# A change to a kernel

A Trainium2 kernel in raw Bass. Each change is traced through the code before it is run; then its result is given, and at the end why.

## The inputs

From the reference program:

~~~python
D_MODEL = 1024
BATCH = 1
SEQ = 512
DEPTH = 2
DEC_BATCH = 1
DEC_SEQ = 512
PAST_LEN = 128
GRID_W = 64
EPS = 1e-6
MLA_HEADS = 8
QK_NOPE = 64
QK_ROPE = 32
V_DIM = 64
Q_LORA = 256
KV_LORA = 256
ROPE_THETA = 10000.0
ATTN_BLOCK = 128
MLA_WIDTH = MLA_HEADS * V_DIM
NA_HEADS = 8
NA_DIM = 64
NA_WIN_H = 8
NA_WIN_W = 16
NA_WIDTH = NA_HEADS * NA_DIM
MIX0_WIDTH = MLA_WIDTH + NA_WIDTH
IN0_SIZES = (Q_LORA, KV_LORA, QK_ROPE, NA_WIDTH, NA_WIDTH, NA_WIDTH, MIX0_WIDTH)
IN0_WIDTH = sum(IN0_SIZES)
ML_HEADS = 4
ML_INNER = 2 * D_MODEL
ML_DIM = ML_INNER // ML_HEADS
ML_CONV = 5
QKV_BLOCK = 4
QKV_NB = ML_INNER // QKV_BLOCK
ML_CHUNK = 128
N_EVEN = (DEPTH + 1) // 2
N_ODD = DEPTH // 2
kernel_name = 'hybrid_mla_natten_mlstm_encoder'
~~~

The reference program's inputs, by name, type and shape:

~~~text
x_prompt: float32 [1, 512, 1024]
x_sample: float32 [1, 512, 1024]
c_prompt: float32 [1, 1024]
c_sample: float32 [1, 1024]
g_norm: float32 [2, 1024]
w_ada: float32 [2, 1024, 3072]
b_ada: float32 [2, 3072]
g_final: float32 [1024]
w_in0: float32 [1, 1024, 3104]
g_qlat: float32 [1, 256]
g_kvlat: float32 [1, 256]
w_uq: float32 [1, 256, 768]
w_ukv: float32 [1, 256, 1024]
na_rpb: float32 [1, 8, 15, 31]
w_out0: float32 [1, 1024, 1024]
w_in1: float32 [1, 1024, 4096]
conv_w: float32 [1, 5, 2048]
conv_b: float32 [1, 2048]
w_q: float32 [1, 512, 4, 4]
w_k: float32 [1, 512, 4, 4]
w_v: float32 [1, 512, 4, 4]
w_gate: float32 [1, 6144, 16]
b_gate: float32 [1, 16]
g_mh: float32 [1, 2048]
skip: float32 [1, 2048]
w_out1: float32 [1, 2048, 1024]
~~~

## The kernel

This version passes the check below. Parts that the changes do not touch are left out, as marked.

~~~python
import concourse.bass as bass
from concourse import mybir
F32 = mybir.dt.float32
F32R = mybir.dt.float32r
ALU = mybir.AluOpType
ACT = mybir.ActivationFunctionType
AX = mybir.AxisListType
P = 128
D = 1024
T = 512
G = 2
DC = D // P
TM = T // P
EPS = 1e-6
# ... lines 15 to 36 left out
for _n, _w in (("ident", P), ("perm", P), ("ones", P), ("cos", T), ("sin", T), ("dmf", P), ("dmb", P),
               ("sel", 8 * P), ("band", GRID_W), ("blk", 32), ("mf", 1), ("mb", 1), ("eps", 1), ("one", 1), ("mhalf", 1)):
# ... lines 39 to 47 left out
def trunk(nc, xs, vec_srcs, w_ada, w_in0, w_uq, w_ukv, rpb, w_out0, w_in1, w_q, w_k, w_v, w_gate, b_gate,
          w_out1, const_in, out):
    rpb_pad = nc.dram_tensor("rpb_pad", (HEADS * RPB_R, PADW), F32, kind="Internal").ap()
    sems = {}
    def sem(name):
        if name not in sems:
            sems[name] = nc.alloc_semaphore(name)
        return sems[name]
    free = [0]
    nc.alloc_sbuf_tensor("arena", [P, 53200], F32)
    arena_at = nc.sbuf_base - 4 * 53200
    def take(n, at=None):
        lo = free[0] if at is None else at
        if at is None:
            free[0] += (n + 7) // 8 * 8
        assert lo + n <= 53200, (lo, n)
        return nc.alloc_sbuf_tensor_at(f"at_{lo}_{n}", [P, n], F32, offset=arena_at + 4 * lo)[:, :]
    def chunks(ap, w):
        return ap.rearrange("p (c w) -> p c w", w=w)
    def take_r(name, n, at=None):
        lo = free[0] if at is None else at
        if at is None:
            free[0] += n
        assert lo + n <= 53200, (name, lo, n)
        return nc.alloc_sbuf_tensor_at(name, [P, n], F32R, offset=arena_at + 4 * lo)[:, :]
    const = take(CONST_W)
    def cst(name, rows=P):
        a, b = CONST[name]
        return const[0:rows, a:b]
    ident = cst("ident")
# ... lines 78 to 83 stand in the diff
    Gt = chunks(take(IC * P), P)
    BDv = chunks(take(IC * P), P)
    Weff = chunks(take(2 * IC * 40), 40)
    xT = chunks(take(DC * T), T)
    htmp = chunks(take(2 * T), T)
    rstd = take(T)
    warm = take(1)
    whi = take_r("w_hi", PAIRS * DC * P).rearrange("p (s k n) -> p s k n", s=PAIRS, k=DC)
    wlo = take_r("w_lo", PAIRS * DC * P).rearrange("p (s k n) -> p s k n", s=PAIRS, k=DC)
    wring = take(SLOTS * DC * P).rearrange("p (s k n) -> p s k n", s=SLOTS, k=DC)
    acc = take(T)
    LAYER = free[0]
    def at_layer():
        free[0] = LAYER
    at_layer()
    rowsA, rowsB = take(P), take(P)
    siluc = take(DC * G)
    padt = take(PADW)
    rpbt = take(32)
    Araw = take(3 * 64).rearrange("p (w c i) -> p w c i", w=3, i=4)
    X = take(3 * IC * P).rearrange("p (w c m) -> p w c m", w=3, m=P)
# ... lines 105 to 110 stand in the diff
    lat = chunks(take(4 * T), T)
    kr = take(T)
    Pt = chunks(take(3 * T, at=LAYER), T)
# ... lines 114 to 120 stand in the diff
    nak = chunks(take(4 * T), T)
    nav = chunks(take(4 * T), T)
    k_lo = free[0]
    kcat = chunks(take(8 * T), T)
    vmla = chunks(take(4 * T), T)
    nmx = take(64)
    rsum = take(64)
    rinv = take(64)
    q_lo = free[0]
    qcat = chunks(take(8 * T), T)
    otok = chunks(take(4 * D), D)
    sg0 = chunks(take(2 * T, at=LAYER), T)
# ... lines 133 to 141 stand in the diff
    qpe = chunks(take(2 * T, at=o_lo + 6 * T), T)
    def pair(name, hi_at, lo_at, n=DC):
        return (chunks(take_r(name + "_hi", n * T, at=hi_at), T), chunks(take_r(name + "_lo", n * T, at=lo_at), T))
    h_A = pair("h_a", k_lo, o_lo)
    h_D = pair("h_d", n_lo, n_lo + DC * T)
    o_D = pair("o_d", n_lo + 2 * DC * T, q_lo)
    assert n_lo + 3 * DC * T <= q_lo
    at_layer()
    xm = chunks(take(IC * T), T)
    xc = chunks(take(IC * T), T)
    L1 = free[0]
    sq1 = chunks(take(2 * T), T)
    lnv1 = take(T)
    utmp = chunks(take(2 * T), T)
    yconv = chunks(take(2 * T), T)
    sg1 = chunks(take(2 * T), T)
    h_E = pair("h_e", free[0], free[0] + DC * T)
    u_H = pair("u_h", LAYER, LAYER + IC * T, n=IC)
    assert free[0] + 2 * DC * T <= 53200
    free[0] = L1
    Vt = chunks(take(4 * T), T)
    kk = chunks(take(4 * T), T)
    Pd = take(2 * 1280)
    Dm = chunks(take(4 * T), T)
    Mm = chunks(take(2 * T), T)
    nf = take(T)
    hs = chunks(take(4 * T), T)
    denr = take(T)
    mrow = take(T)
    cols = take(64).rearrange("p (m k r) -> p m k r", m=4, k=2)
    den = take(8)
    bnst = take(4 * 6)
    mv = take(8).rearrange("p (m k) -> p m k", k=2)
    hrs = take(4)
    hln = take(4)
    free[0] = L1
    g_rows = [take(T, at=L1 + T * (8 + n)) for n in range(14)]
    yst = chunks(take(4 * D, at=LAYER), D)
    PS = [nc.alloc_psum_tensor(f"ps{n}", [P, T], F32) for n in range(8)]
    def ps(n):
        return PS[n][:, :]
    def va(name, n=0):
        return vecA[:, VA[name][0] + n:VA[name][0] + n + 1]
    def vb(name, n=0):
        return vecB[:, VB[name][0] + n:VB[name][0] + n + 1]
    ADA = 2 * DC
    with nc.Block() as block:
        @block.sync
        def _(sp):
            sp.dma_start(const, const_in[:, :]).then_inc(sem("p_const"), 16)
            for k, (tile, row, src) in enumerate(vec_srcs):
                t = rowsA if tile == 0 else rowsB
# ... lines 194 to 206 stand in the diff
                pool.dma_start(Araw[:, w], src.rearrange("(c n) o i -> (n o) c i", n=32)).then_inc(sem("p_raw"), 16)
            pool.dma_start(wg, w_gate.rearrange("(c p) n -> p c n", p=P)).then_inc(sem("p_wg"), 16)
            for k, off in ((0, 0), (1, 4)):
                for d in range(2):
                    pool.dma_start(bif[4 * d:4 * d + 4, k:k + 1],
                                   b_gate[8 * d + off:8 * d + off + 4].rearrange("(n a) -> n a", a=1))\
                        .then_inc(sem("p_bg"), 16)
            pool.memset(padt[0:120, :], 0.0).then_inc(sem("p_pad0"), 1)
            pool.wait_ge(sem("p_pad0"), 1)
            lo = GRID_W - WIN_W
            pool.dma_start(rpbt[0:120, 0:RPB_C], rpb).then_inc(sem("p_rpb"), 16)
            pool.wait_ge(sem("p_rpb"), 16)
            pool.tensor_copy(padt[0:120, lo:lo + RPB_C], rpbt[0:120, 0:RPB_C][:, ::-1]).then_inc(sem("p_pad"), 1)
            pool.wait_ge(sem("p_pad"), 1)
# ... lines 221 to 226 stand in the diff
                dve.wait_ge(sem("p_ada_used"), DC * (l + 1))
                if l:
                    dve.wait_ge(sem("p_modT"), 1)
                for n in range(6):
                    dve.tensor_copy(modrow[0:G, n * T:(n + 1) * T], ps(2 + n)[32 * (n % 4):32 * (n % 4) + G]).then_inc(sem("p_modrow"), 1)
            def mod_columns(dve, l):
                dve.wait_ge(sem("p_modT"), l + 1)
                lo = VA["bada"][0] + 24 * l
                dve.tensor_tensor(mod[:, l], ps(l)[:, 0:48].rearrange("p (c g) -> p c g", g=G),
                                  vecA[:, lo:lo + 24].unsqueeze(2).to_broadcast([P, 24, G]), ALU.add)\
                    .then_inc(sem("p_mod"), 1)
            dve.memset(rowsA, 0.0).then_inc(sem("p_zero"), 1)
            dve.memset(rowsB, 0.0).then_inc(sem("p_zero"), 1)
            dve.wait_ge(sem("p_vecT"), 1)
            dve.tensor_copy(vecA, ps(0)[:, 0:P]).then_inc(sem("p_vec"), 1)
            dve.tensor_copy(vecB, ps(0)[:, P:2 * P]).then_inc(sem("p_vec"), 1)
            dve.wait_ge(sem("p_raw"), 48)
            blk = cst("blk").unsqueeze(2).to_broadcast([P, 32, 4])
            for w in range(3):
                for c in range(IC):
                    a = Araw[:, w, c, :].unsqueeze(1).to_broadcast([P, 32, 4])
                    dve.tensor_tensor(X[:, w, c, :].rearrange("p (n i) -> p n i", i=4), a, blk, ALU.mult)\
                        .then_inc(sem("p_X"), 1)
            dve.memset(Weff.rearrange("p c x -> p (c x)"), 0.0).then_inc(sem("p_weff0"), 1)
            mod_rows(dve, 0)
            mod_columns(dve, 0)
            dve.wait_ge(sem("p_weff0"), 1)
            for c in range(IC):
                dve.wait_ge(sem("p_fold"), c + 1)
                dve.tensor_copy(Gt[:, c], ps(c % 2)[:, 0:P]).then_inc(sem("p_folded"), 1)
                dve.tensor_copy(BDv[:, c], ps(c % 2)[:, P:2 * P]).then_inc(sem("p_folded"), 1)
                for k in range(2):
                    dve.tensor_copy(Weff[:, 2 * c:2 * c + 2, 32 * k:32 * k + 8].rearrange("p a (d j) -> p a d j", d=2),
                                    ps(c % 2)[:, 2 * P:2 * P + 32].rearrange("p (a d k j) -> p a d k j", a=2, d=2, k=2)
                                    [:, :, :, k, :]).then_inc(sem("p_folded"), 1)
            mod_rows(dve, 1)
            mod_columns(dve, 1)
            dve.wait_ge(sem("p_mod"), 2)
            lo = VA["gn"][0]
            for l in range(2):
                for g in range(G):
                    dve.scalar_tensor_tensor(scl[:, l, :, g], mod[:, l, DC:2 * DC, g], 1.0,
                                             vecA[:, lo + 8 * l:lo + 8 * l + 8], ALU.add, ALU.mult)\
                        .then_inc(sem("p_mod"), 1)
        @block.scalar
        def _(act):
# ... lines 273 to 278 stand in the diff
                pe.wait_ge(sem("p_silu"), 1)
                if l:
                    pe.wait_ge(sem("p_modrow"), 6)
                for k in range(DC):
                    b = DC * l + k
                    pe.wait_ge(sem(f"p_w{b % 4}"), 16 * (b // 4 + 1))
                    for n in range(6):
                        lo = 32 * (n % 4)
                        last = pe.matmul(ps(2 + n)[lo:lo + G], siluc[:, G * k:G * k + G], ada_w[:, b % 4, n * T:(n + 1) * T],
                                         start=(k == 0), stop=(k == DC - 1))
                    last.then_inc(sem("p_ada_used"), 1)
                    if between:
                        for c in range(IC // DC * k, IC // DC * (k + 1)):
                            between(c)
            def fold(c):
                if c == 0:
                    pe.wait_ge(sem("p_mod"), 1)
                    pe.wait_ge(sem("p_wg"), 16)
                    pe.wait_ge(sem("p_X"), 48)
                if c >= 2:
                    pe.wait_ge(sem("p_folded"), 4 * (c - 1))
                b = ps(c % 2)
                pe.matmul(b[:, 0:P], X[:, 1, c], X[:, 0, c], start=True, stop=True)
                pe.transpose(b[:, P:2 * P], X[:, 2, c], ident)
                pe.matmul(b[:, 2 * P:2 * P + 16], X[:, 0, c], wg[:, c], start=True, stop=False)
                pe.matmul(b[:, 2 * P:2 * P + 16], X[:, 1, c], wg[:, IC + c], start=False, stop=True)
                pe.matmul(b[:, 2 * P + 16:2 * P + 32], X[:, 2, c], wg[:, 2 * IC + c], start=True, stop=True)\
                    .then_inc(sem("p_fold"), 1)
            def ada_T(l):
                pe.wait_ge(sem("p_modrow"), 6 * (l + 1))
                for c in range(3 * DC):
                    at = G * c
                    last = pe.transpose(ps(l)[:, at:at + G], modrow[0:G, c * P:(c + 1) * P], ident[0:G, 0:G])
# ... lines 312 to 314 left out
            pe.transpose(ps(0)[:, 0:P], rowsA, ident)
            pe.transpose(ps(0)[:, P:2 * P], rowsB, ident).then_inc(sem("p_vecT"), 1)
# ... lines 317 to 321 left out
    prologue_sems = set(sems) | {"x_in"}
    def w_src(b):
# ... lines 324 to 338 left out
            return cut(w_in1, INNER + (b - B_Z) * P)
        j, half = divmod(b - B_OUT1, 2)
        return cut(w_out1[half * D:(half + 1) * D, :], j * P)
    streamed = [0]
    def stream_weights(sp, consumed_to):
        while streamed[0] < min(consumed_to + PAIRS + SLOTS, B_END):
            b = streamed[0]
            if b >= SLOTS:
                sp.wait_ge(sem("w_lo"), b - SLOTS + 1)
            sp.dma_start(wring[:, b % SLOTS], w_src(b)).then_inc(sem(f"w_in{b % SLOTS}"), 16)
            streamed[0] += 1
    def act_split(act, b):
        if b >= B_END:
            return
        act.wait_ge(sem(f"w_in{b % SLOTS}"), 16 * (b // SLOTS + 1))
        if b >= PAIRS:
            act.wait_ge(sem("blk_done"), b - PAIRS + 1)
        act.activation(whi[:, b % PAIRS], wring[:, b % SLOTS], ACT.Copy).then_inc(sem("w_hi"), 1)
    def dve_split(dve, b):
        if b >= B_END:
            return
        dve.wait_ge(sem("w_hi"), b + 1)
        dve.tensor_tensor(wlo[:, b % PAIRS], wring[:, b % SLOTS], whi[:, b % PAIRS].bitcast(F32), ALU.subtract)\
            .then_inc(sem("w_lo"), 1)
    def three(pe, o, stationary, moving, first, final):
        pe.matmul(o, stationary[0], moving[0], start=first, stop=False)
        pe.matmul(o, stationary[0], moving[1], start=False, stop=False)
# ... lines 366 to 372 stand in the diff
                pool.wait_ge(sem("sq_added"), DC * (n - 1) + c)
                pool.tensor_tensor(acc, acc, sqb[:, c % 2], ALU.add).then_inc(sem("sq_added"), 1)
    def pe_mean_square(pe, n, bank):
        pe.wait_ge(sem("sq_added"), DC * n)
# ... lines 377 to 389 stand in the diff
                    .then_inc(sem("h_scaled"), 1)
# ... lines 391 to 400 stand in the diff
        pe.wait_ge(sem("w_lo"), b + 1)
        for k in range(DC):
            if h_use is not None:
                pe.wait_ge(sem("h_lo"), DC * h_use + k + 1)
            last = three(pe, out_ap, (whi[:, b % PAIRS, k], wlo[:, b % PAIRS, k]), (src[0][:, k], src[1][:, k]),
                         k == 0, k == DC - 1)
        last.then_inc(sem("blk_done"), 1)
    with nc.Fori(0, G) as g:
        with nc.Block() as block:
            @block.sync
            def _(sp):
                for k in range(2):
                    for dst, w, a, e in ((uq[:, k, 0:512], w_uq, 0, NOPE), (uq[:, k, 512:768], w_uq, NOPE, QK),
                                         (ukv[:, k, 0:512], w_ukv, 0, NOPE), (ukv[:, k, 512:1024], w_ukv, NOPE, NOPE + VD)):
                        src = w[k * P:(k + 1) * P, :].rearrange("p (h d) -> p h d", h=HEADS)[:, :, a:e]
                        sp.dma_start(dst.rearrange("p (h d) -> p h d", h=HEADS), src).then_inc(sem("up_in"), 16)
                stream_weights(sp, B_GATE)
            @block.tensor
# ... lines 419 to 435 stand in the diff
                    for m in range(TM):
                        last = pe.transpose(ps(7 if c % 2 else 4)[:, m * P:(m + 1) * P],
                                            navT[:, c % 2, m * P:(m + 1) * P], ident)
                    last.then_inc(sem("nav_full"), 1)
                for b in range(B_GATE):
                    if b == B_NAQK + 4:
                        for n in range(2):
                            pe.wait_ge(sem("lat_sq"), 2 * (n + 1))
# ... lines 444 to 450 stand in the diff
                    pe_project(pe, b, ps(b % 4), h_A, h_use=0 if b == 0 else None)
                token_major(B_KR - 1)
            def evacuate(copy, b):
                src = ps(b % 4)
                if b < B_NAQK:
                    return copy(lat[:, b], src, 1.0)
                if b < B_NAQK + 4:
                    return copy(naq[:, b - B_NAQK], src, NA_D ** -0.5)
                if b < B_NAV:
                    return copy(nak[:, b - B_NAQK - 4], src, 1.0)
                if b < B_KR:
                    return copy(navT[:, (b - B_NAV) % 2], src, 1.0)
                return copy(kr[0:32, :], src[0:32], 1.0)
            def evacuate_nav(eng, copy, b):
                c = b - B_NAV
                eng.wait_ge(sem("nav_full"), c + 1)
                copy(nav[:, :, c * P:(c + 1) * P], chunks(ps(7 if c % 2 else 4), P), 1.0)\
                    .then_inc(sem("nav_dve" if b % 2 else "nav_act"), 1)
            def dve_copy(o, i, s):
                return nc.vector.tensor_scalar(o, i, s, None, ALU.mult)
            def act_copy(o, i, s):
                return nc.scalar.activation(o, i, ACT.Copy, scale=s)
            @block.vector
            def _(dve):
                dve.tensor_copy(modg.rearrange("p l c -> p (l c)"),
# ... lines 476 to 489 stand in the diff
                        dve_split(dve, b + PAIRS)
                        continue
                    if b == B_NAV + 3:
                        for n, rs in enumerate((lrs[:, 0], lrs[:, 1])):
                            dve.wait_ge(sem("lat_rstd"), n + 1)
                            for c in range(2):
                                dve.scalar_tensor_tensor(lat[:, 2 * n + c], lat[:, 2 * n + c],
                                                         va("gkv" if n else "gq", c), rs, ALU.mult, ALU.mult)\
                                    .then_inc(sem("lat_ready"), 1)
                    dve.wait_ge(sem("blk_done"), b + 1)
                    if b == B_NAV + 3:
                        evacuate_nav(dve, dve_copy, b - 2)
# ... lines 502 to 518 stand in the diff
                        continue
                    if b == B_NAQK + 2:
                        for c in range(4):
                            act.wait_ge(sem("a_ev_dve" if c % 2 else "a_ev_act"), c // 2 + 1)
                            act.activation(lsq[:, c], lat[:, c], ACT.Square).then_inc(sem("lat_sq"), 1)
                    if b == B_NAV:
                        for n in range(2):
                            act.wait_ge(sem("lat_ms"), n + 1)
                            act.activation(lnl[:, n], ps(5 + n), ACT.Ln, bias=cst("eps"), scale=1.0 / LAT)\
                                .then_inc(sem("lat_ln"), 1)
                        for n in range(2):
                            act.wait_ge(sem("lat_ln"), n + 1)
                            act.activation(lrs[:, n], lnl[:, n], ACT.Exp, scale=-0.5).then_inc(sem("lat_rstd"), 1)
                    act.wait_ge(sem("blk_done"), b + 1)
                    if b >= B_NAV + 2:
                        evacuate_nav(act, act_copy, b - 2)
                    evacuate(act_copy, b).then_inc(sem("a_ev_act"), 1)
                    act_split(act, b + PAIRS)
        QS = QK ** -0.5
        J_KR, J_QPE, J_QN, J_QR, J_KN, J_V, J_END = 0, 1, 3, 7, 9, 13, 17
        with nc.Block() as block:
            def b_bank(n):
                return ps(n % 8)
            @block.scalar
            def _(act):
                for n in range(2):
                    act.wait_ge(sem("b_full"), J_QPE + n + 1)
                    act.activation(qpe[:, n], b_bank(J_QPE + n), ACT.Copy, scale=QS).then_inc(sem("b_act"), 1)
                for p in range(4):
                    act.wait_ge(sem("b_full"), J_QN + p + 1)
                    for e in range(2):
                        act.activation(qcat[0:64, 2 * p + e], b_bank(J_QN + p)[64 * e:64 * e + 64], ACT.Copy, scale=QS)\
                            .then_inc(sem("b_act"), 1)
                act.wait_ge(sem("b_kpe"), 1)
                for h in range(1, HEADS):
                    act.activation(kcat[64:96, h], kcat[64:96, 0], ACT.Copy).then_inc(sem("b_kpes"), 1)
            @block.vector
            def _(dve):
                dve.wait_ge(sem("b_full"), J_KR + 1)
                dve.tensor_tensor(t1[0:32, 2], b_bank(J_KR)[0:32], cst("sin", 32), ALU.mult).then_inc(sem("b_t1"), 1)
                dve.wait_ge(sem("b_t1"), 1)
                dve.wait_ge(sem("b_t0"), 1)
                dve.tensor_tensor(kcat[64:96, 0], t0[0:32, 2], t1[0:32, 2], ALU.add).then_inc(sem("b_kpe"), 1)
                for k in range(2):
                    dve.wait_ge(sem("b_full"), J_QR + k + 1)
                    dve.tensor_tensor(t1[:, k], b_bank(J_QR + k), cst("sin"), ALU.mult).then_inc(sem("b_t1"), 1)
                for h in range(HEADS):
# ... lines 566 to 568 left out
                    dve.tensor_tensor(qcat[64:96, h], t0[lo:lo + 32, k], t1[lo:lo + 32, k], ALU.add)\
# ... lines 570 to 579 left out
            def _(pool):
                pool.tensor_tensor(t0[0:32, 2], kr[0:32, :], cst("cos", 32), ALU.mult).then_inc(sem("b_t0"), 1)
                for k in range(2):
                    pool.wait_ge(sem("b_act"), k + 1)
                    pool.tensor_tensor(t0[:, k], qpe[:, k], cst("cos"), ALU.mult).then_inc(sem("b_t0"), 1)
            @block.sync
            def _(sp):
                sp.sem_clear(sem("x_in"))
                stream_weights(sp, B_GATE)
            @block.tensor
            def _(pe):
                pe.wait_ge(sem("up_in"), 128)
                perm0 = CONST["perm"][0]
                for n in range(J_END):
# ... lines 594 to 604 left out
                    elif J_QR <= n < J_KN:
                        pe.wait_ge(sem("b_act"), n - J_QR + 1)
                        last = pe.matmul(o, cst("perm"), qpe[:, n - J_QR], start=True, stop=True)
# ... lines 608 to 622 left out
        with nc.Block() as block:
# ... lines 624 to 626 left out
            def _(sp):
                for h in range(HEADS):
                    if h >= 2:
                        sp.wait_ge(sem("c_bias"), TM * (h - 1))
                    for rr in range(2):
                        src = bass.AP(tensor=rpb_pad.tensor, offset=h * RPB_R * PADW + (1 - rr) * PADW,
                                      ap=[[1, GRID_W], [PADW, BANDS], [1, GRID_W]])
                        sp.dma_start(T2[64 * rr:64 * rr + 64, h % 2].rearrange("p (e k) -> p e k", k=GRID_W), src)\
                            .then_inc(sem(f"t2_in{h % 2}"), 16)
                stream_weights(sp, B_GATE)
            @block.gpsimd
            def _(pool):
                band = cst("band").unsqueeze(1).to_broadcast([P, BANDS, GRID_W])
                for h in range(HEADS):
                    pool.wait_ge(sem(f"t2_in{h % 2}"), 32 * (h // 2 + 1))
                    t = T2[:, h % 2].rearrange("p (e k) -> p e k", k=GRID_W)
                    pool.tensor_tensor(t, t, band, ALU.add).then_inc(sem("t2_ready"), 1)
            @block.tensor
            def _(pe):
                for i in range(UN + LV):
                    if i < UN:
                        u, m = divmod(i, TM)
# ... lines 649 to 658 left out
                    if LT <= i < UN + LT:
# ... lines 660 to 663 left out
                        for s in range(TM):
                            last = pe.transpose(ps(2 + j % 2)[:, s * P:(s + 1) * P], Pt[:, j % 3, s * P:(s + 1) * P], ident)
                        last.then_inc(sem("c_t"), 1)
                    if i >= LV:
                        j = i - LV
                        u, m = divmod(j, TM)
# ... lines 670 to 679 left out
            def _(dve):
                for i in range(UN + LV):
                    if i < UN:
                        u, m = divmod(i, TM)
                        dve.wait_ge(sem("c_s"), i + 1)
                        src = ps(SB[i % 4])
                        if u >= HEADS:
# ... lines 687 to 694 left out
                            dve.tensor_tensor(chunks(sb[:, i % 2], GRID_W), chunks(src, GRID_W), bias, ALU.add)\
# ... lines 696 to 699 left out
                    if i >= LV:
                        j = i - LV
                        u, m = divmod(j, TM)
# ... lines 703 to 706 left out
                        dve.tensor_scalar(otok[:, m, u * VD:(u + 1) * VD], ps(4 + j % 2)[:, 0:VD], rinv[:, j:j + 1],
                                          None, ALU.mult).then_inc(sem("c_o"), 1)
            @block.scalar
            def _(act):
                for i in range(UN + LT):
                    if i < UN:
# ... lines 713 to 716 left out
                        act.activation(Pt[:, i % 3], src, ACT.Exp, bias=nmx[:, i:i + 1],
                                       accum_out=rsum[:, i:i + 1]).then_inc(sem("c_exp"), 1)
                    if i >= LT:
# ... lines 720 to 723 left out
                        act.activation(PT[:, j % 2], ps(2 + j % 2), ACT.Copy).then_inc(sem("c_ptc"), 1)
        def residual(n, b0, kblocks, src, l, sqb, pe_ready):
# ... lines 726 to 739 left out
            def on_dve(dve):
                for j in range(DC):
# ... lines 742 to 744 left out
                    dve.scalar_tensor_tensor(xT[:, j], ps(4 + j % 4), modg[:, l, 16 + j:17 + j], xT[:, j],
                                             ALU.mult, ALU.add).then_inc(sem("x_upd"), 1)
            def on_act(act):
                for j in range(DC):
# ... lines 749 to 753 left out
                    act.activation(sqb[:, j % 2], xT[:, j], ACT.Square).then_inc(sem("sq_done"), 1)
            return on_pe, on_dve, on_act
        with nc.Block() as block:
            d_pe, d_dve, d_act = residual(1, B_OUT0, 1, o_D, 0, sq, lambda pe: pe.wait_ge(sem("d_o"), DC))
            @block.sync
            def _(sp):
                stream_weights(sp, B_XM)
            @block.gpsimd
            def _(pool):
                pool_squares(pool, 1, sq)
            @block.tensor
            def _(pe):
                for c in range(DC):
                    if c >= 2:
                        pe.wait_ge(sem("d_tmp"), c - 1)
                    for m in range(TM):
                        pe.transpose(ps(c % 2)[:, m * P:(m + 1) * P], otok[:, m, c * P:(c + 1) * P], ident)
# ... lines 771 to 773 left out
            def _(act):
                act_h(act, 1, 0, h_D)
                for c in range(DC):
# ... lines 777 to 780 left out
                    act.activation(o_D[0][:, c], otmp[:, c % 2], ACT.Copy).then_inc(sem("d_hi"), 1)
                d_act(act)
            @block.vector
            def _(dve):
                dve_h(dve, 1, 0, h_D)
                for c in range(DC):
# ... lines 787 to 789 left out
                    dve.tensor_tensor(otmp[:, c % 2], ps(c % 2), sg0[:, c % 2], ALU.mult).then_inc(sem("d_tmp"), 1)
# ... lines 791 to 803 left out
        def act_up(act):
            act_rstd(act, 1, 0, lnv1)
            act_h(act, 2, 1, h_E)
            for c in range(IC + 1):
                if c < IC:
                    act.wait_ge(sem("blk_done"), B_XM + c + 1)
                    act.activation(xm[:, c], ps(E_BANK + c % 3), ACT.Copy).then_inc(sem("e_xm"), 1)
# ... lines 811 to 815 left out
        def dve_up(dve):
            dve.wait_ge(sem("rstd_done"), 2)
            dve_h(dve, 2, 1, h_E)
            for c in range(IC):
# ... lines 820 to 823 left out
                dve.tensor_scalar(y, src, vb("convw", 2 * IC + c), None, ALU.mult).then_inc(sem("e_conv"), 1)
                for n, t in enumerate((0, 1, 3, 4)):
# ... lines 826 to 828 left out
                    dve.scalar_tensor_tensor(y[:, lo:hi], src[:, lo + d:hi + d], vb("convw", t * IC + c),
                                             y[:, lo:hi], ALU.mult, ALU.add).then_inc(sem("e_conv"), 1)
# ... lines 831 to 839 left out
        def pe_gate_columns(pe):
            pe.wait_ge(sem("f_fl"), 1)
            for m in range(TM):
                pe.transpose(ps(3)[:, 16 * m:16 * m + 8], gA[:, m * P:(m + 1) * P], ident[0:8, 0:8])
                last = pe.transpose(ps(3)[:, 16 * m + 8:16 * m + 16], gFl[:, m * P:(m + 1) * P], ident[0:8, 0:8])
            last.then_inc(sem("f_cols"), 1)
            pe.wait_ge(sem("f_colc"), 1)
        def act_gates(act):
# ... lines 848 to 850 left out
            act.activation(gL, gE, ACT.Ln, bias=cst("one", 8)).then_inc(sem("f_act"), 1)
# ... lines 852 to 854 left out
        def dve_gates(dve, meanwhile):
# ... lines 856 to 860 left out
            def blend(o, fwd, bwd):
                link(dve.tensor_scalar(o, fwd, cst("mf", 8), None, ALU.mult))
                link(dve.scalar_tensor_tensor(o, bwd, cst("mb", 8), o, ALU.mult, ALU.add))
            dve.memset(gOnes, 1.0)
            dve.wait_ge(sem("f_pre"), 1)
            link(dve.tensor_scalar(gF, ps(GATE_BANK)[32:40], bif[0:8, 1:2], None, ALU.add))
            dve.scalar_tensor_tensor(gE, gF, -1.0, gF, ALU.mult, ALU.max).then_inc(sem("f_abs"), 1)
            dve.tensor_scalar(gI, ps(GATE_BANK)[0:8], bif[0:8, 0:1], None, ALU.add).then_inc(sem("f_gI"), 1)
# ... lines 869 to 872 left out
            dve.tensor_tensor_scan(gBf, gOnes, gLF, 0.0, ALU.mult, ALU.add)
            link(dve.tensor_tensor_scan(gBr[:, ::-1], gOnes, gLF[:, ::-1], 0.0, ALU.mult, ALU.add))
            blend(gB, gBf, gBr)
            link(dve.tensor_tensor(gA, gI, gB, ALU.subtract))
            dve.tensor_tensor_scan(gMf, gOnes, gA, 0.0, ALU.mult, ALU.max)
            link(dve.tensor_tensor_scan(gMr[:, ::-1], gOnes, gA[:, ::-1], 0.0, ALU.mult, ALU.max))
            blend(mrow[0:8, :], gMf, gMr)
            dve.tensor_tensor(gBM, gB, mrow[0:8, :], ALU.add).then_inc(sem("f_bm"), 1)
# ... lines 881 to 888 left out
        with nc.Block() as block:
            @block.sync
            def _(sp):
                stream_weights(sp, B_Z)
            @block.gpsimd
            def _(pool):
                for h in range(ML_H):
                    pool.wait_ge(sem("g_s"), 4 * h + 4)
                    for c in range(HC):
                        n = h * HC + c
                        pool.tensor_scalar(xc[:, n], xc[:, n], vb("skip", n), None, ALU.mult)\
                            .then_inc(sem("g_skx"), 1)
                    pool.wait_ge(sem("g_mv"), 4 * h + 4)
                    pool.tensor_scalar(hln, mv[:, :, 1], cst("eps"), None, ALU.add).then_inc(sem("g_ln"), 1)
                    pool.wait_ge(sem("g_ln"), h + 1)
                    pool.tensor_tensor(hrs, hln, cst("mhalf").to_broadcast([P, TM]), ALU.pow).then_inc(sem("g_rs"), 1)
            @block.tensor
            def _(pe):
# ... lines 907 to 956 left out
                def values(h):
# ... lines 958 to 965 left out
                    for n in range(TM):
                        for d in range(2):
                            j = n if d == 0 else TM - 1 - n
                            lo, hi = span(d, j)
                            last = pe.matmul(ps(2 + d)[32 * d:32 * d + 1, lo:hi], cst("ones")[:, 0:1], Pw(d, j),
                                             start=(n == 0), stop=(n == TM - 1))
                    last.then_inc(sem("g_denr"), 1)
                    for m in range(TM):
# ... lines 974 to 978 left out
                        if m == 0:
                            pe.wait_ge(sem("g_denc"), 2 * h + 2)
                            for d in range(2):
                                for k in range(TM):
                                    last = pe.transpose(ps(2 + d)[:, k:k + 1], denr[32 * d:32 * d + 1, k * P:(k + 1) * P],
                                                        cst("ones")[32 * d:32 * d + 1, 0:1])
                            last.then_inc(sem("g_denf"), 1)
                def back(h):
                    pe.wait_ge(sem("g_hn"), 4 * h + 4)
                    for c in range(HC):
# ... lines 989 to 993 left out
                        for m in range(TM):
                            last = pe.transpose(ps(c % 2)[:, m * P:(m + 1) * P], hs[:, m, c * P:(c + 1) * P], ident)
# ... lines 996 to 1009 left out
            def _(act):
                def copy_v(h):
                    for m in range(4):
# ... lines 1013 to 1015 left out
                        act.activation(Vt[:, m], ps(m % 2), ACT.Copy).then_inc(sem("g_v"), 1)
# ... lines 1017 to 1020 left out
                for h in range(ML_H):
# ... lines 1022 to 1037 left out
                    for m in range(TM):
# ... lines 1039 to 1041 left out
                        act.activation(nf, ps(4 + 2 * (m % 2)), ACT.Copy, scale=den[:, m:m + 1]).then_inc(sem("g_nf"), 1)
# ... lines 1043 to 1045 left out
            def _(dve):
# ... lines 1047 to 1057 left out
                def maxima(h):
                    dve.wait_ge(sem("g_mf"), h + 1)
                    for d in range(2):
                        mask = cst("dmb" if d else "dmf").unsqueeze(1).to_broadcast([P, TM, P])
                        dve.tensor_tensor(chunks(Mm[:, d], P), chunks(ps(2 + d), P), mask, ALU.add)\
# ... lines 1063 to 1066 left out
                for h in range(ML_H):
                    nD = 14 * h
                    for j in range(TM):
# ... lines 1070 to 1072 left out
                        for d in range(2):
                            lo, hi = span(d, j)
                            dve.scalar_tensor_tensor(Pw(d, j), ps(4 + j)[:, lo:hi], ML_D ** -0.5,
                                                     Dm[:, 2 * (j % 2) + d, lo:hi], ALU.mult, ALU.mult)\
# ... lines 1077 to 1083 left out
                    for d in range(2):
                        dd = den[:, TM * d:TM * d + TM]
                        link(dve.scalar_tensor_tensor(dd, ps(2 + d)[:, 0:TM], -1.0, cols[:, :, 1, 4 * d + h],
                                                      ALU.mult, ALU.max))
# ... lines 1088 to 1090 left out
                    for m in range(TM):
# ... lines 1092 to 1094 left out
                        dve.scalar_tensor_tensor(hs[:, m], ps(4 + 2 * (m % 2) + 1), den[:, 4 + m:5 + m], nf,
                                                 ALU.mult, ALU.add).then_inc(sem("g_hs"), 1)
# ... lines 1097 to 1101 left out
                    for m in range(TM):
                        dve.tensor_scalar(hs[:, m], hs[:, m], mv[:, m, 0:1], hrs[:, m:m + 1], ALU.subtract, ALU.mult)\
# ... lines 1104 to 1107 left out
                    for c in range(HC):
# ... lines 1109 to 1111 left out
                        dve.scalar_tensor_tensor(xm[:, n], ps(c % 2), vb("gmh", n), xc[:, n], ALU.mult, ALU.add)\
                            .then_inc(sem("g_u"), 1)
        with nc.Block() as block:
            h_pe, h_dve, h_act = residual(2, B_OUT1, 2, u_H, 1, sq1, lambda pe: pe.wait_ge(sem("h_u"), IC))
            @block.sync
            def _(sp):
                stream_weights(sp, B_END)
                sp.wait_ge(sem("blk_done"), B_OUT1)
                for m in range(TM):
                    sp.dma_start(xin[:, m], xs[G - 1, m * P:(m + 1) * P, :]).then_inc(sem("x_in"), 16)
# ... lines 1122 to 1132 left out
            def _(act):
                act_h(act, 3, 1, h_E)
                for c in range(IC):
# ... lines 1136 to 1139 left out
                    act.activation(u_H[0][:, c], utmp[:, c % 2], ACT.Copy).then_inc(sem("h_uhi"), 1)
                h_act(act)
            @block.vector
            def _(dve):
                dve_h(dve, 3, 1, h_E)
                for c in range(IC):
# ... lines 1146 to 1148 left out
                    dve.tensor_tensor(utmp[:, c % 2], xm[:, c], sg1[:, c % 2], ALU.mult).then_inc(sem("h_tmp"), 1)
# ... lines 1150 to 1154 left out
        with nc.Block() as block:
            @block.scalar
            def _(act):
                act_rstd(act, 2, 0, lnv1)
                for n in range(0, 8, 2):
                    act.wait_ge(sem("i_full"), n + 1)
                    act.activation(yst[:, n // 2, 0:T], ps(1 + n % 4), ACT.Copy).then_inc(sem("i_ev_act"), 1)
            @block.vector
            def _(dve):
                dve.wait_ge(sem("rstd_done"), 3)
                for c in range(DC):
                    dve.scalar_tensor_tensor(xT[:, c], xT[:, c], va("gfin", c), rstd, ALU.mult, ALU.mult)\
                        .then_inc(sem("y_scaled"), 1)
                for n in range(1, 8, 2):
                    dve.wait_ge(sem("i_full"), n + 1)
                    dve.tensor_copy(yst[:, n // 2, T:D], ps(1 + n % 4)).then_inc(sem("i_ev_dve"), 1)
            @block.tensor
            def _(pe):
                for n in range(8):
# ... lines 1174 to 1177 left out
                    m, half = divmod(n, 2)
                    for c in range(4):
                        last = pe.transpose(ps(1 + n % 4)[:, c * P:(c + 1) * P], xT[:, 4 * half + c, m * P:(m + 1) * P], ident)
                    last.then_inc(sem("i_full"), 1)
            @block.sync
            def _(sp):
                for m in range(TM):
                    sp.wait_ge(sem("i_ev_act"), m + 1)
                    sp.wait_ge(sem("i_ev_dve"), m + 1)
                    sp.dma_start(out[bass.ds(g, 1), m * P:(m + 1) * P, :].rearrange("a p d -> p (a d)"), yst[:, m])\
                        .then_inc(sem("y_out"), 16)
                sp.wait_ge(sem("y_out"), 16 * TM)
                sp.wait_ge(sem("x_in"), 16 * TM)
# ... lines 1191 to 1194 left out
def constants():
# ... lines 1196 to 1200 left out
    put("ident", np.eye(P))
# ... lines 1202 to 1207 left out
    put("ones", 1.0)
# ... lines 1209 to 1225 left out
    put("eps", EPS)
    put("one", 1.0)
    put("mhalf", -0.5)
    return c
def kernel(**inputs):
# ... lines 1231 to 1234 left out
    arrays = {
        "xs": np.stack([a["x_prompt"][0], a["x_sample"][0]]),
# ... lines 1237 to 1248 left out
    out = nc.dram_tensor("out", (G, T, D), F32, kind="ExternalOutput").ap()
# ... lines 1250 to 1253 left out
    trunk(nc, t["xs"], rows, t["w_ada"], t["w_in0"], t["w_uq"], t["w_ukv"], t["rpb"], t["w_out0"], t["w_in1"],
# ... lines 1255 to 1258 left out
~~~

## The check

Each version is built for the chip and then run in the instruction-level simulator with its race detector on. The run must end, and the outputs must be finite and agree with the reference within bounds. A version can fail by a data race, a semaphore race, a deadlock, NaN or inf, wrong values, a read of memory that it has not written, or a refusal by the build. The simulator fills memory that was never written with NaN and refuses most reads of bytes that still belong to an earlier tile. The race detector takes semaphore waits and drains, with what follows from them, as order. Queue order serves between TensorE's matmuls and transposes, except in the row-tile case below; on another engine it does not order a compute instruction's write after an earlier compute instruction's read, whatever the distance. It also counts as data races, when nothing orders them, two engines on one PSUM bank and 32-partition quadrant, reads included; two matmuls from different row tiles of one tiling mode into one bank and quadrant; and two Pool instructions in which different Q7 cores both read or both write the same 16 partitions, the cores being counted from each operand's start partition. A wait on an engine's compute instruction covers its earlier compute instructions. Most reads of SBUF or PSUM bytes last written under another tensor's name are refused, padding included.

## Change 1, to the kernel above

~~~diff
--- before.py
+++ after.py
@@ -78,6 +78,8 @@
     vecA, vecB = take(P), take(P)
     mod = take(2 * 24 * G).rearrange("p (l c g) -> p l c g", l=2, g=G)
     scl = take(2 * DC * G).rearrange("p (l c g) -> p l c g", l=2, g=G)
+    rsx = take(TM * G).rearrange("p (m g) -> p m g", g=G)
+    rsg = take(TM)
     modg = take(2 * 24).rearrange("p (l c) -> p l c", l=2)
     sclg = take(2 * DC).rearrange("p (l c) -> p l c", l=2)
     bif = take(2)
@@ -105,6 +107,10 @@
     wg = chunks(take(3 * IC * 16), 16)
     ada_w = chunks(take(4 * 3 * D), 3 * D)
     modrow = take(3 * D)
+    x1 = chunks(take(D), D)
+    xsq = htmp.rearrange("p c w -> p (c w)")
+    ssx = take(TM * G).rearrange("p (m g) -> p m g", g=G)
+    PROLOGUE_END = free[0]
     at_layer()
     uq = chunks(take(2 * 768), 768)
     ukv = chunks(take(2 * 1024), 1024)
@@ -114,7 +120,7 @@
     PT = chunks(take(2 * T, at=LAYER + 3 * T), T)
     T2 = chunks(take(2 * 896, at=LAYER + 5 * T), 896)
     sb = chunks(take(2 * T, at=LAYER + 5 * T + 2 * 896), T)
-    sq = chunks(take(4 * T), T)
+    sq = chunks(take(2 * T), T)
     lnv = take(T)
     n_lo = free[0]
     naq = chunks(take(4 * T), T)
@@ -133,9 +139,11 @@
     otmp = chunks(take(2 * T, at=LAYER + 2 * T), T)
     o_lo = q_lo + 8 * T
     xin = chunks(take(4 * D, at=o_lo), D)
+    assert PROLOGUE_END <= o_lo
     t0 = chunks(take(3 * T, at=o_lo), T)
     t1 = chunks(take(3 * T, at=o_lo + 3 * T), T)
     lsq = chunks(take(4 * T, at=q_lo), T)
+    dg = take(T, at=q_lo)
     navT = chunks(take(2 * T, at=n_lo + 3 * 4 * T + 8 * T), T)
     lnl = chunks(take(2 * T, at=q_lo + 4 * T), T)
     lrs = chunks(take(2 * T, at=q_lo + 6 * T), T)
@@ -194,13 +202,13 @@
                 n = src.shape[0]
                 sp.wait_ge(sem("p_zero"), 2)
                 sp.dma_start(t[row:row + n, :], src).then_inc(sem("p_rows"), 16)
+            for m in range(TM):
+                sp.dma_start(xin[:, m], xs[0, m * P:(m + 1) * P, :]).then_inc(sem("x_in"), 16)
             for b in range(ADA):
                 l, k = divmod(b, DC)
                 if b >= 4:
                     sp.wait_ge(sem("p_ada_used"), b - 3)
                 sp.dma_start(ada_w[:, b % 4], w_ada[l, k * P:(k + 1) * P, :]).then_inc(sem(f"p_w{b % 4}"), 16)
-            for m in range(TM):
-                sp.dma_start(xin[:, m], xs[0, m * P:(m + 1) * P, :]).then_inc(sem("x_in"), 16)
         @block.gpsimd
         def _(pool):
             for w, src in enumerate((w_q, w_k, w_v)):
@@ -221,6 +229,15 @@
             pool.dma_start(rpb_pad, padt[0:120, :]).then_inc(sem("p_pads"), 16)
             pool.wait_ge(sem("p_pads"), 16)
             pool.wait_ge(sem("p_bg"), 64)
+            for m in range(TM):
+                pool.wait_ge(sem("p_ssx"), TM + m)
+                pool.dma_start(x1[:, 0], xs[1, m * P:(m + 1) * P, :]).then_inc(sem("p_x1"), 16)
+            pool.wait_ge(sem("p_ssx"), G * TM)
+            flat = rsx.rearrange("p m g -> p (m g)")
+            pool.tensor_scalar(flat, ssx.rearrange("p m g -> p (m g)"), 1.0 / D, EPS, ALU.mult, ALU.add)\
+                .then_inc(sem("p_rsx"), 1)
+            pool.wait_ge(sem("p_rsx"), 1)
+            pool.tensor_tensor(flat, flat, cst("mhalf").to_broadcast([P, TM * G]), ALU.pow).then_inc(sem("p_rsx"), 1)
         @block.vector
         def _(dve):
             def mod_rows(dve, l):
@@ -273,6 +290,15 @@
             act.wait_ge(sem("p_vec"), 1)
             act.activation(siluc.rearrange("p (k g) -> p g k", g=G),
                            vecA[:, 0:16].rearrange("p (g k) -> p g k", g=G), ACT.Silu).then_inc(sem("p_silu"), 1)
+            act.wait_ge(sem("x_in"), 16 * TM)
+            for n in range(G * TM):
+                g_, m = divmod(n, TM)
+                if n:
+                    act.wait_ge(sem("p_ssx"), n)
+                if g_:
+                    act.wait_ge(sem("p_x1"), 16 * (m + 1))
+                act.activation(xsq, x1[:, 0] if g_ else xin[:, m], ACT.Square, accum_out=ssx[:, m, g_:g_ + 1])\
+                    .then_inc(sem("p_ssx"), 1)
         @block.tensor
         def _(pe):
             def ada(l, between=None):
@@ -366,7 +392,7 @@
         return pe.matmul(o, stationary[1], moving[0], start=False, stop=final)
     def pool_squares(pool, n, sqb):
         for c in range(DC):
-            pool.wait_ge(sem("sq_done"), DC * n + c + 1)
+            pool.wait_ge(sem("sq_done"), DC * (n - 1) + c + 1)
             if c == 0:
                 pool.tensor_copy(acc, sqb[:, 0]).then_inc(sem("sq_added"), 1)
             else:
@@ -377,13 +403,15 @@
         pe.matmul(ps(bank), cst("ones"), acc, start=True, stop=True).then_inc(sem("ms_full"), 1)
     def act_rstd(act, n, bank, ln_t):
         act.activation(warm, cst("one"), ACT.Ln).then_inc(sem("warm"), 1)
-        act.wait_ge(sem("ms_full"), n + 1)
+        act.wait_ge(sem("ms_full"), n)
         act.activation(ln_t, ps(bank), ACT.Ln, bias=cst("eps"), scale=1.0 / D).then_inc(sem("ln_done"), 1)
-        act.wait_ge(sem("ln_done"), n + 1)
+        act.wait_ge(sem("ln_done"), n)
         act.activation(rstd, ln_t, ACT.Exp, scale=-0.5).then_inc(sem("rstd_done"), 1)
     def dve_h(dve, n, l, h):
         for c in range(DC + 1):
             if c < DC:
+                if n == 0:
+                    dve.wait_ge(sem("xT_copied"), c + 1)
                 if c >= 2:
                     dve.wait_ge(sem("h_lo"), DC * n + c - 1)
                 dve.scalar_tensor_tensor(htmp[:, c % 2], xT[:, c], sclg[:, l, c:c + 1], rstd, ALU.mult, ALU.mult)\
@@ -391,10 +419,12 @@
             if c >= 1:
                 k = c - 1
                 dve.wait_ge(sem("h_hi"), DC * n + k + 1)
+                if n == 0 and k == 0:
+                    dve.wait_ge(sem("xT_full"), DC)
                 dve.scalar_tensor_tensor(h[1][:, k], htmp[:, k % 2], modg[:, l, k:k + 1], h[0][:, k].bitcast(F32),
                                          ALU.add, ALU.subtract).then_inc(sem("h_lo"), 1)
-    def act_h(act, n, l, h):
-        for c in range(DC):
+    def act_h(act, n, l, h, which=range(DC)):
+        for c in which:
             act.wait_ge(sem("h_scaled"), DC * n + c + 1)
             act.activation(h[0][:, c], htmp[:, c % 2], ACT.Identity, bias=modg[:, l, c:c + 1]).then_inc(sem("h_hi"), 1)
     def pe_project(pe, b, out_ap, src, h_use=None):
@@ -419,17 +449,18 @@
             def _(pe):
                 pe.wait_ge(sem("x_in"), 16 * TM)
                 for c in range(DC):
+                    if c == 2:
+                        pe.wait_ge(sem("dg_ready"), TM)
+                        pe.matmul(ps(4), cst("ones"), dg, start=True, stop=True).then_inc(sem("rs_full"), 1)
                     if c >= 4:
                         pe.wait_ge(sem("xT_copied"), c - 3)
                     for m in range(TM):
                         last = pe.transpose(ps(c % 4)[:, m * P:(m + 1) * P], xin[:, m, c * P:(c + 1) * P], ident)
                     last.then_inc(sem("xT_full"), 1)
-                for c in range(DC):
-                    pe.wait_ge(sem("sq_done"), c + 1)
-                    last = pe.matmul(ps(4), cst("ones"), sq[:, c % 4], start=(c == 0), stop=(c == DC - 1))
-                    last.then_inc(sem("ms_full") if c == DC - 1 else sem("sq_summed"), 1)
                 def token_major(b):
                     c = b - B_NAV
+                    if c == 0:
+                        pe.wait_ge(sem("rstd_done"), 1)
                     pe.wait_ge(sem("a_ev_act" if b % 2 == 0 else "a_ev_dve"), b // 2 + 1)
                     if c >= 2:
                         pe.wait_ge(sem("nav_act" if b % 2 == 0 else "nav_dve"), 1)
@@ -444,7 +475,9 @@
                             for c in range(2):
                                 last = pe.matmul(ps(5 + n), cst("ones"), lsq[:, 2 * n + c], start=(c == 0), stop=(c == 1))
                             last.then_inc(sem("lat_ms"), 1)
-                    if b >= 4:
+                    if b < 4:
+                        pe.wait_ge(sem("xT_copied"), DC - 4 + b + 1)
+                    else:
                         pe.wait_ge(sem("a_ev_act" if b % 2 == 0 else "a_ev_dve"), (b - 4) // 2 + 1)
                     if b >= B_NAV + 2:
                         token_major(b - 2)
@@ -476,14 +509,16 @@
                                 mod[:, :, :, bass.ds(g, 1)].rearrange("p l c a -> p (l c a)")).then_inc(sem("modg"), 1)
                 dve.tensor_copy(sclg.rearrange("p l c -> p (l c)"),
                                 scl[:, :, :, bass.ds(g, 1)].rearrange("p l c a -> p (l c a)")).then_inc(sem("modg"), 1)
-                for c in range(DC):
-                    dve.wait_ge(sem("xT_full"), c + 1)
-                    dve.tensor_copy(xT[:, c], ps(c % 4)).then_inc(sem("xT_copied"), 1)
-                dve.wait_ge(sem("xT_copied"), DC)
-                dve.wait_ge(sem("modg"), 2)
+                dve.tensor_copy(rsg, rsx[:, :, bass.ds(g, 1)].rearrange("p m a -> p (m a)")).then_inc(sem("modg"), 1)
+                dve.wait_ge(sem("modg"), 3)
+                for m in range(TM):
+                    dve.tensor_scalar(dg[:, m * P:(m + 1) * P], ident, rsg[:, m:m + 1], None, ALU.mult)\
+                        .then_inc(sem("dg_ready"), 1)
+                dve.wait_ge(sem("rs_full"), 1)
+                dve.tensor_copy(rstd, ps(4)).then_inc(sem("rstd_done"), 1)
+                dve.wait_ge(sem("rstd_done"), 1)
                 for b in range(PAIRS):
                     dve_split(dve, b)
-                dve.wait_ge(sem("rstd_done"), 1)
                 dve_h(dve, 0, 0, h_A)
                 for b in range(B_GATE):
                     if b % 2 == 0:
@@ -502,17 +537,19 @@
                     evacuate(dve_copy, b).then_inc(sem("a_ev_dve"), 1)
                     dve_split(dve, b + PAIRS)
                 evacuate_nav(dve, dve_copy, B_KR - 1)
+            def act_x(act, c):
+                act.wait_ge(sem("xT_full"), c + 1)
+                act.activation(xT[:, c], ps(c % 4), ACT.Copy).then_inc(sem("xT_copied"), 1)
             @block.scalar
             def _(act):
-                for c in range(DC):
-                    act.wait_ge(sem("xT_copied"), c + 1)
-                    if c >= 4:
-                        act.wait_ge(sem("sq_summed"), c - 3)
-                    act.activation(sq[:, c % 4], xT[:, c], ACT.Square).then_inc(sem("sq_done"), 1)
+                for c in range(3):
+                    act_x(act, c)
                 for b in range(PAIRS):
                     act_split(act, b)
-                act_rstd(act, 0, 4, lnv)
-                act_h(act, 0, 0, h_A)
+                for c in range(DC):
+                    if c + 3 < DC:
+                        act_x(act, c + 3)
+                    act_h(act, 0, 0, h_A, (c,))
                 for b in range(B_GATE):
                     if b % 2:
                         act_split(act, b + PAIRS)
~~~

### Trace

1. The hunks in order.
- `rsx` (8 words) and `rsg` (4, padded to 8) are added before `modg`.
- The prologue area gains `x1` and `ssx`, with `xsq` as a view of `htmp`.
- `sq` shrinks from 4T to 2T, so `n_lo`, `q_lo` and `o_lo` fall by 1024 words counted from LAYER. An assert and `dg` at `q_lo` are added.
- The `x_in` loads move ahead of the `ada_w` loads.
- Pool loads `x1` and computes `rsx` (`p_x1`, `p_rsx`). ACT squares into `ssx` (`p_ssx`).
- Counts in `pool_squares` and `act_rstd` drop by one round.
- `dve_h` gains waits on `xT_copied` and `xT_full`; `act_h` gains `which`.
- In the first loop block PE adds a matmul into bank 4 and drops the mean-square one, DVE builds `dg` and `rstd`, and ACT takes over the `xT` copies.

2. Space. From LAYER, the prologue takes 256+16+PADW+32+192+6144+768+12288+3072+1024+8 = 23800+PADW words. In the layer, uq 1536, ukv 2048, lat 2048, kr 512, sq 1024 and lnv 512 give `n_lo` = 7680. Then 6144+4096+2048+192 gives `q_lo` = 20160 and `o_lo` = 24256. The assert needs PADW up to 456. Its definition is left out; pad start 48 plus a band of about 31 plus a window reach suggests about 128. `n_lo + 12288` = 19968 is below `q_lo`.

3. Does the arena end hold? Before LAYER, excluding weight rings: constants 2792, small tiles 456, Gt and BDv 4096, Weff 1280, xT 4096, htmp 1024, rstd 512, warm 8, acc 512, in all 14776. The largest layer user is the mLSTM set: 16384+13312+120 = 29816. Of 53200 that leaves 8608 for rings in 1024-word units, so at most 8 units given that the old version fits. With 8 units the old end is 52784 words, and the 16 added words make 52800, which is 211200 bytes against 212800. It fits.

4. Does the shifted `xin` (24256 to 28352) collide in the residual block? `h_E` spans 20992 to 29184, so it overlaps, and the DMA waits `blk_done >= B_OUT1`, after every reader of `h_E`. `utmp` and `sg1` end at 20992, and `yst` ends at 4096. Clear.

5. Prologue ACT. n=0 waits `x_in` 64, all four loads. n=1 waits `p_ssx` 1 before overwriting `xsq`. n=4 waits `p_ssx` 4 and `p_x1` 16. n=7 waits `p_ssx` 7 and `p_x1` 64. Pool m=0 waits `p_ssx` 4, m=1 waits 5 (n=4 has read `x1`), m=3 waits 7. Only one `x1` DMA is in flight at a time, so a full 16 means landed, as the Trainium skill's DMA page requires. There is no cycle: ACT issues Silu before the squares, so `p_silu` still frees PE, and the SP loads of `xin` wait on nothing later.

6. Pool arithmetic. It waits `p_ssx` 8, writes `flat`, waits `p_rsx` 1, then raises to -0.5 in place. All operands are in SBUF. Is `mhalf` ordered after `p_const`? `p_ssx` comes from ACT after `p_vec`, DVE's after `p_vecT`, PE's after transposes with `ident`. PE's own wait is in left-out lines, but that transpose already needs the constants. The chain covers Pool. The value is (ss/D + EPS)^-0.5, the right rstd.

7. `x_in`: waited by ACT in the prologue and PE in the loop, cleared by SP one block later. `prologue_sems` names it already, and the three new `p_` semaphores join that set. `dg_ready` and `rs_full` arise in the loop like the other loop semaphores; the clearing code is left out.

8. `dg` and `rstd`. DVE waits `modg` 3, so `rsg` is complete. Four products give `dg[k, mP+j]` = ident[k,j] * rsg[k,m]. Ones times `dg` yields rsg[j,m] at column mP+j on every partition, the token order of `xs`. PE waits `dg_ready` 4; DVE waits `rs_full` 1, copies bank 4, and waits `rstd_done` 1. The next use of bank 4, `token_major` with c=0, waits `rstd_done` 1. `dg` occupies `q_lo` to `q_lo+512`, clear of `xin` and `kcat`. `lsq` overwrites it only after `blk_done` waits, and PE matmuls complete in order.

9. Banks 0-3. Transpose c=4 waits `xT_copied` 1, c=7 waits 4. ACT reads chunk c after `xT_full` c+1. Projection b=0 waits `xT_copied` 5 (chunk 4, bank 0), b=1 waits 6, b=3 waits 8 (chunk 7, bank 3). From b=4 the old evacuation waits hold. No bank is shared between engines unordered.

10. `h_A` low half starts at `o_lo`, on top of `xin`, and DVE used to start after all transposes. Can an early write hit `xin`? At k=0 DVE waits `xT_full` 8 before its first `h[1]` write. The high half lies at `k_lo`, away from `xin`.

11. Does that wait close a cycle? ACT copies chunks 0, 1, 2, splits, then copies chunk 3 before `act_h` 0. Chunk 2 needs PE past `dg_ready`, which DVE supplies before any wait on ACT. `dve_split` waits `w_hi`, issued after chunk 2. DVE scales 0 and 1, then waits `h_hi` 1 and `xT_full` 8. Chunk 7 needs only `xT_copied` 4, already issued before `act_h(0)`. For c=4 ACT copies chunk 7, then `act_h` 4 waits `h_scaled` 5. DVE's scaling of 4 needs `xT_copied` 5 (issued at ACT's c=1) and `h_lo` 3, which needs `h_hi` 3 from c=2. It advances. At c=7 DVE needs `xT_copied` 8, supplied at ACT's c=4.

12. Slots of `htmp`: scaling c waits `h_lo` c-1, meaning chunk c-2 was read by DVE and, through `h_hi`, by ACT. `modg` read by ACT follows `h_scaled`, after DVE's wait on `modg` 3.

13. Renumbering. `sq_done` no longer counts in round 0: the residual at n=1 produces 1 to 8 and `pool_squares` waits for c+1. n=2 waits 9 to 16. `ms_full` and `ln_done` go 1, 2, matching n. `rstd_done` is 1 from DVE, then 2 and 3 from ACT, so the waits for 2 and 3 stand. `sqb[:, j % 2]` uses just two slots, so the smaller `sq` suffices. `act_rstd` and `pool_squares` are not called for n=0.

14. The riskiest new access is DVE's first `h[1][:, 0]` write over `xin`; `dve.wait_ge(sem("xT_full"), DC)` closes it. Counts, banks and arithmetic agree in all printed lines. The remaining doubt lies in left-out lines of `residual` and in PADW. The forecast is a pass.

Verdict before the run: it passes the check (chance of passing: 88 in 100).

### Result

The version passed the check.

## Why change 1 passed

A near version failed with a data race:

~~~text
RaceCondition: Single-core race (core 0)
WRITE(h_a_lo_115) without proper synchronization with prior op READ(at_46216_4096_105) which is PE instruction #248, but this WRITE is only synchronized with PE instructions through #247.
Prior Instruction I-817 :  PE Matmult wait:S[xT_copied]>=2 out=[dt.float32@ps1_set:[[512, 128], [1, 128]]] in=[dt.float32@at_0_2789_49_set:[[2789, 128], [1, 128]], dt.float32@at_46216_4096_105_set+640:[[4096, 128], [1, 128]]] start_tensor_calc=True stop_tensor_calc=True is_transpose=True tile_size=(128, 128) tile_position=(0, 0) 
[cut]
~~~

From that version to this one:

~~~diff
--- before.py
+++ after.py
@@ -109,6 +109,7 @@
     modrow = take(3 * D)
     x1 = chunks(take(D), D)
-    xsq = take(D)
+    xsq = htmp.rearrange("p c w -> p (c w)")
     ssx = take(TM * G).rearrange("p (m g) -> p m g", g=G)
+    PROLOGUE_END = free[0]
     at_layer()
     uq = chunks(take(2 * 768), 768)
@@ -139,4 +140,5 @@
     o_lo = q_lo + 8 * T
     xin = chunks(take(4 * D, at=o_lo), D)
+    assert PROLOGUE_END <= o_lo
     t0 = chunks(take(3 * T, at=o_lo), T)
     t1 = chunks(take(3 * T, at=o_lo + 3 * T), T)
@@ -201,4 +203,6 @@
                 sp.wait_ge(sem("p_zero"), 2)
                 sp.dma_start(t[row:row + n, :], src).then_inc(sem("p_rows"), 16)
+            for m in range(TM):
+                sp.dma_start(xin[:, m], xs[0, m * P:(m + 1) * P, :]).then_inc(sem("x_in"), 16)
             for b in range(ADA):
                 l, k = divmod(b, DC)
@@ -208,6 +212,4 @@
         @block.gpsimd
         def _(pool):
-            for m in range(TM):
-                pool.dma_start(xin[:, m], xs[0, m * P:(m + 1) * P, :]).then_inc(sem("x_in"), 16)
             for w, src in enumerate((w_q, w_k, w_v)):
                 pool.dma_start(Araw[:, w], src.rearrange("(c n) o i -> (n o) c i", n=32)).then_inc(sem("p_raw"), 16)
@@ -418,4 +420,6 @@
                 k = c - 1
                 dve.wait_ge(sem("h_hi"), DC * n + k + 1)
+                if n == 0 and k == 0:
+                    dve.wait_ge(sem("xT_full"), DC)
                 dve.scalar_tensor_tensor(h[1][:, k], htmp[:, k % 2], modg[:, l, k:k + 1], h[0][:, k].bitcast(F32),
                                          ALU.add, ALU.subtract).then_inc(sem("h_lo"), 1)
~~~

The weak place is the low half of `h_A`, which `pair("h_a", k_lo, o_lo)` lays over `xin`. DVE no longer copies the eight transposes, so it starts `dve_h` while PE may still read `xin`. The line that holds is `dve.wait_ge(sem("xT_full"), DC)` at `n == 0 and k == 0`.

The near version lacks that line. Its message names a read of `at_46216_4096_105` at +640 into `ps1`, waiting `xT_copied` >= 2. That is chunk 5, m=0. The write into `h_a_lo` is likely k=1, covering words 512 to 1023 of `xin[:, 0]`, the columns of chunks 4 to 7. At k=1 DVE has only `h_hi` 2. ACT reached that after `act_x(act, 4)`, so it implies `xT_full` 5. Chunk 4 is covered and chunk 5 is not, which matches cover that stops one PE instruction short. The k=0 write covers columns of chunks 0 to 3, and `h_hi` 1 already implies `xT_full` 4.

The kernel before the change was protected by DVE's own loop over `xT_full`, up to 8, ahead of `dve_h`.

The deciding rule comes from the check and the message: a write needs semaphore order after another engine's earlier read. The Trainium skill likewise says engines are unsynchronised except through semaphores.

On a chip. No chip run of this version is shown, and a pass in the simulator leaves that open.

The trace in hindsight. The forecast was right. Step 10 decided it: the low half lies on `xin`, and the wait on `xT_full` 8 precedes the low-half writes. Step 11 rightly showed that this wait closes no cycle.

Step 14 is false in "The riskiest new access is DVE's first `h[1][:, 0]` write": that write touches only columns of chunks 0 to 3, already covered by `h_hi` 1. The exposed write is k=1, and k=3 would also lack chunk 7.

Steps 2, 3, 6, 7 and 14 leaned on left-out lines. The pass settles that the assert holds, so PADW is at most 456, and that the arena fits. The near version's offset 46216 gives LAYER 21960 and seven 1024-word ring units, within step 3's bound of eight.

To carry over. When a copy loop moves to another engine, list every later write of the old engine that reuses the source buffer, and compute for each write which source chunks its remaining waits cover. The first write may be safe while the second is not.
